# A change to a kernel

A Trainium2 kernel in raw Bass. Each change is traced through the code before it is run; then its result is given, and at the end why.

## The inputs

From the reference program:

~~~python
D_MODEL = 2048
BATCH = 1
SEQ = 256
DEPTH = 1
CHUNK = 64
EPS = 1e-6
NEG_INF = -1e30
D_MIX = D_MODEL
DIFF_WIDTH = D_MIX // 2
GMLP_WIDTH = D_MIX - DIFF_WIDTH
DIFF_HEADS = 8
DIFF_QK_DIM = DIFF_WIDTH // DIFF_HEADS // 2
DIFF_V_DIM = 2 * DIFF_QK_DIM
ROPE_DIMS = DIFF_QK_DIM // 4
ROPE_THETA = 500000.0
Q_BLOCK = 128
GMLP_GROUPS = 8
GMLP_GROUP_CH = GMLP_WIDTH // GMLP_GROUPS
GMLP_LEN = 128
Q_COLS = DIFF_HEADS * 2 * DIFF_QK_DIM
K_COLS = DIFF_HEADS * 2 * DIFF_QK_DIM
V_COLS = DIFF_HEADS * DIFF_V_DIM
U_COLS = GMLP_WIDTH
Z_COLS = GMLP_WIDTH
IN_COLS = Q_COLS + K_COLS + V_COLS + U_COLS + Z_COLS
PEER_HEADS = 8
PEER_N_KEYS = 128
PEER_N_EXPERTS = PEER_N_KEYS * PEER_N_KEYS
PEER_QUERY_DIM = 256
PEER_HALF = PEER_QUERY_DIM // 2
PEER_TOPK = 16
PEER_TOKEN_BLOCK = 128
kernel_name = "hymba_diffattn_gmlp_peer_block"
_drawn_inputs = setup_inputs
def setup_inputs(seed: int = 0) -> dict:
    key = jax.random.key(seed)
    ks = jax.random.split(key, 20)
    f32 = jnp.float32
    nrm = lambda k, shape, s: jax.random.normal(k, shape, f32) * s
    gain = lambda k, shape: 1.0 + 0.02 * jax.random.normal(k, shape, f32)
    return {
        "x": jax.random.normal(ks[0], (BATCH, SEQ, D_MODEL), f32),
        "mix_norm_g": gain(ks[1], (DEPTH, D_MODEL)),
        "w_in": nrm(ks[2], (DEPTH, D_MODEL, IN_COLS), D_MODEL ** -0.5),
        "lambda_q1": nrm(ks[3], (DEPTH, DIFF_QK_DIM), 0.1),
        "lambda_k1": nrm(ks[4], (DEPTH, DIFF_QK_DIM), 0.1),
        "lambda_q2": nrm(ks[5], (DEPTH, DIFF_QK_DIM), 0.1),
        "lambda_k2": nrm(ks[6], (DEPTH, DIFF_QK_DIM), 0.1),
        "subln_g": gain(ks[7], (DEPTH, DIFF_V_DIM)),
        "gmlp_z_norm_g": gain(ks[8], (DEPTH, GMLP_WIDTH)),
        "gmlp_w_s": nrm(ks[9], (DEPTH, GMLP_GROUPS, GMLP_LEN, GMLP_LEN), GMLP_LEN ** -0.5),
        "gmlp_b_s": gain(ks[10], (DEPTH, GMLP_GROUPS, GMLP_LEN)),
        "gmlp_out_g": gain(ks[11], (DEPTH, GMLP_WIDTH)),
        "w_out": nrm(ks[12], (DEPTH, D_MIX, D_MODEL), D_MIX ** -0.5),
        "ffn_norm_g": gain(ks[13], (DEPTH, D_MODEL)),
        "peer_w_q": nrm(ks[14], (DEPTH, D_MODEL, PEER_HEADS * PEER_QUERY_DIM), D_MODEL ** -0.5),
        "peer_sub_keys": nrm(ks[15], (DEPTH, PEER_HEADS, 2, PEER_N_KEYS, PEER_HALF), PEER_HALF ** -0.5),
        "peer_u": nrm(ks[16], (DEPTH, PEER_N_EXPERTS, D_MODEL), D_MODEL ** -0.5),
        "peer_v": nrm(ks[17], (DEPTH, PEER_N_EXPERTS, D_MODEL), 0.3),
        "final_norm_g": gain(ks[18], (D_MODEL,)),
    }
def setup_inputs(seed=0):
    import zlib
    import numpy as np
    out = dict(_drawn_inputs(seed))
    spreads = {}
    factors = {'lambda_q1': 3.294,
     'lambda_q2': 64.0,
     'subln_g': 12.623,
     'gmlp_z_norm_g': 21.557,
     'gmlp_b_s': 18.962,
     'gmlp_out_g': 10.647,
     'ffn_norm_g': 11.407,
     'final_norm_g': 8.046}
    for name, (base, spread) in spreads.items():
        noise = np.random.default_rng([zlib.crc32(name.encode()), seed]).standard_normal(out[name].shape)
        drawn = base * np.exp(spread * noise) if base else spread * noise
        out[name] = __import__('jax').numpy.asarray(drawn.astype(out[name].dtype))
    for name, factor in factors.items():
        out[name] = (out[name] * factor).astype(out[name].dtype)
    return out
~~~

## The kernel

This version passes the check below. Parts that the changes do not touch are left out, as marked.

~~~python
import math
import numpy as np
import concourse.bass as bass
from concourse import mybir
from contextlib import ExitStack
FP32 = mybir.dt.float32
FP32R = mybir.dt.float32r
U32 = mybir.dt.uint32
ALU = mybir.AluOpType
ACT = mybir.ActivationFunctionType
AX = mybir.AxisListType
P = 128
T, D = 256, 2048
TT = T // P
KT = D // P
HALF = D // 2
BANK = 512
HEADS, QK, VD = 8, 64, 128
ROT = 8
# ... lines 20 to 23 left out
PH, TOPK, NKEYS = 8, 16, 128
HC = 2 * PH
FLOOR = -3.0e38
NEG = -1e30
UNIT = 1024
N_PROJ, N_OUT, N_WQ = 5 * KT, 2 * KT, 2 * HC
OUT0 = N_PROJ
WQ0 = OUT0 + N_OUT
WQ_END = WQ0 + N_WQ
RAW_SLOTS, HI_SLOTS, LO_SLOTS = 4, 4, 2
# ... lines 34 to 45 stand in the diff
N_U, N_V = 2 * NKEYS, 2 * NKEYS
DT = HALF // P
Q_, K_, V_, Z_, U_ = range(5)
# ... lines 49 to 54 left out
PIECES = HC + 2 + PH + 2 * 7 + 1
PLAIN = set(range(HC)) | set(range(HC + 2, HC + 2 + PH))
# ... lines 57 to 90 stand in the diff
V_BANKS = (5, 6, 7, 3, 4, 2, 0, 1)
# ... lines 92 to 101 left out
def hybrid_peer_block(nc, x, w_in, w_out, wq_t, keys_t, u_t, peer_u, peer_v, ws_t, bs_t, gain_t, ffn_gain, z_gain,
                      final_gain, lambdas, rope, out):
    ctx = ExitStack()
    with ctx:
        base = (nc.sbuf_base + 63) // 64 * 64
        def at(name, off, shape, dt=FP32):
            return nc.alloc_sbuf_tensor_at(name, shape, dt, offset=base + off)
        def sem(name):
            return ctx.enter_context(nc.semaphore(name))
        KB = 1024
        store = at("store", 0, [P, NKEYS, ND])
        X = at("X", 0, [P, TT, D])
        GRP = at("GRP", 16 * KB, [P, 5, TT, HALF])
        MIX = at("MIX", 56 * KB, [P, TT, D])
        QT = at("QT", 72 * KB, [P, HEADS, T])
        KTr = at("KTr", 80 * KB, [P, HEADS, T])
        PR = at("PR", 88 * KB, [P, 2, 2, T])
        AM = at("AM", 92 * KB, [P, 2, T])
        AT = at("AT", 94 * KB, [P, 2, P])
# ... lines 121 to 126 left out
        WST = at("WST", 192 * KB, [P, GROUPS, P])
        LAMV = at("LAMV", 197 * KB, [P, 4, QK])
        ROPE = at("ROPE", 198 * KB, [P, 2, TT, ROT])
        SC = at("SC", 44 * KB, [P, TT, HC, NKEYS])
        QTQ = at("QTQ", 60 * KB, [P, HC, T])
# ... lines 132 to 140 left out
        ROWS = at("ROWS", 92 * KB, [P, 3, PH * TOPK])
        SPK = at("SPK", 94 * KB, [P, 3, PICKS], U32)
        KEYS = at("KEYS", 96 * KB, [P, HC, NKEYS])
# ... lines 144 to 150 stand in the diff
        FG = at("FG", 0, [P, D])
        FJ = at("FJ", 8 * KB, [P, HALF])
# ... lines 153 to 157 left out
        V_RAW = at("V_RAW", 128 * KB, [P, V_RING, UNIT])
# ... lines 159 to 170 stand in the diff
            t = at(name, off[0], shape, dt)
            off[0] += (n + 31) // 32 * 32
            return t
        SEL4 = at("SEL4", off[0] + 16 * ND, [P, NA])
# ... lines 175 to 181 stand in the diff
        IDENT = small("IDENT", [P, P])
        IOTA = small("IOTA", [P, NKEYS])
        GT = small("GT", [P, 3, KT])
        BS = small("BS", [P, GROUPS])
        SS = small("SS", [P, 12])
# ... lines 187 to 193 left out
        DOTS = small("DOTS", [P, 2, NG])
        PS = ctx.enter_context(nc.psum_tensor("PS", [P, 8, BANK], FP32))
# ... lines 196 to 198 left out
        spk_dram = nc.dram_tensor("spk_spill", [NS, 3, PICKS], U32).ap()
        raw_ready = [sem(f"raw_ready{i}") for i in range(RAW_SLOTS)]
        hi_ready, used = sem("hi_ready"), sem("used")
        lo_ready = [sem(f"lo_ready{i}") for i in range(LO_SLOTS)]
# ... lines 203 to 214 left out
        tr_done, tr_hi, tr_lo = sem("tr_done"), sem("tr_hi"), sem("tr_lo")
# ... lines 216 to 221 left out
        heads_ready = sem("heads_ready")
# ... lines 223 to 229 stand in the diff
        ring_ready = [sem(f"ring_ready{i}") for i in range(RING)]
        v_ready = [sem(f"v_ready{i}") for i in range(V_RING)]
        top_ready, low_dve, low_pool = sem("top_ready"), sem("low_dve"), sem("low_pool")
# ... lines 233 to 239 stand in the diff
        row_ready = [sem(f"row_ready{i}") for i in range(ROW_SLOTS)]
        halves, dots, dots_gelu, sel_ready = sem("halves"), sem("dots"), sem("dots_gelu"), sem("sel_ready")
# ... lines 242 to 316 left out
        def _(pool):
# ... lines 318 to 336 left out
            for n in range(BESIDE0 + 1, BESIDE1, 2):
                pool.wait_ge(hi_ready, n + 1)
                pool.wait_ge(used, n - (LO_SLOTS - 1))
                nc.gpsimd.tensor_tensor(LO[:, n % 2, :], RAW[:, n % 4, :], HI[:, n % 4, :].bitcast(FP32),
                                        ALU.subtract).then_inc(lo_ready[n % 2], 1)
            pool.wait_ge(x1_ready, 8)
            for tt in range(TT):
                pool.dma_start(x1_dram[tt * P:(tt + 1) * P, :], X[:, tt, :]).then_inc(x1_saved, 16)
# ... lines 345 to 354 stand in the diff
            pool.wait_ge(fgain_ready, 16 * 2)
            pool.wait_ge(xs_back, 16)
            for half in range(2):
                cols = slice(half * HALF, (half + 1) * HALF)
# ... lines 359 to 369 stand in the diff
                pool.wait_ge(top_ready, n + 1)
# ... lines 371 to 383 stand in the diff
                    pool.wait_ge(low_dve, LOW_COUNT[2 * j + 4])
                    low(2 * j + 5)
                if j == ROWS_SAVED_AT:
                    pool.wait_ge(spk, 1)
# ... lines 388 to 407 stand in the diff
            late += [(FG[:, c * BANK:(c + 1) * BANK], final_gain[:, c * BANK:(c + 1) * BANK].broadcast_to([P, BANK]), fg_ready)
                     for c in range(D // BANK)]
            for k in range(len(HALF_STEPS) + ROW_SLOTS, HALVES):
# ... lines 411 to 421 left out
        def _(act):
            def hi_part(slot):
                nc.scalar.activation(HI[:, slot, :], RAW[:, slot, :], ACT.Copy).then_inc(hi_ready, 1)
            def hi(n):
                act.wait_ge(raw_ready[n % 4], 16 * (n // RAW_SLOTS + 1))
# ... lines 427 to 436 stand in the diff
                    act.wait_ge(sums, n_sums[0])
# ... lines 438 to 442 left out
            def transposed_hi(kp, bank, count, gain):
                act.wait_ge(tr_done, count)
                for k in (2 * kp, 2 * kp + 1):
                    src = PS[:, bank, (k % 2) * T:(k % 2 + 1) * T]
                    ins = nc.scalar.activation(xT[:, k, 0, :], src, ACT.Copy, scale=GT[:, gain, k:k + 1])
# ... lines 448 to 557 left out
            nc.scalar.activation(XS[:, 1, HALF:D], X[:, 1, HALF:D], ACT.Copy, scale=SS[:, 9:10]).then_inc(xs_last, 1)
            for kp in range(KT // 2):
# ... lines 560 to 568 stand in the diff
                    act.wait_ge(used, WQ_END - HI_SLOTS + n + 1)
                else:
                    act.wait_ge(top_used, n - HI_SLOTS + 1)
                    act.wait_ge(low_pool if by_pool(n - HI_SLOTS) else low_dve, LOW_COUNT[n - HI_SLOTS])
                nc.scalar.activation(HI[:, n % HI_SLOTS, :], raw_of(n), ACT.Copy).then_inc(top_ready, 1)
            def gelu(j):
                act.wait_ge(summed, j + 1)
                if j < SPREAD0:
                    nc.scalar.activation(store[:, j, :], store[:, j, :], ACT.Gelu_apprx_tanh).then_inc(gelus, 1)
                    return
                t = gated(j)
# ... lines 580 to 590 stand in the diff
                act.wait_ge(picks_tr, o + 1)
                rows = S0 if tt else P
                nc.scalar.activation(EG[:, :, tt * P:tt * P + rows],
                                     PS[:, 7 - o, 0:3 * P].rearrange("p (a b) -> p a b", b=P)[:, :, 0:rows], ACT.Copy)                    .then_inc(picks_out, 1)
# ... lines 595 to 602 left out
            def put_gates(b):
                if b == 0:
                    act.wait_ge(spk_saved, 16)
                act.wait_ge(g_mul, b + 1)
                j0, t0 = SPREAD0 + b, b * TOKB
# ... lines 608 to 613 stand in the diff
                    act.wait_ge(low_used, N_U + 2 * (q - W_PAIRS) + 2)
                if 2 * q < NKEYS:
                    act.wait_ge(g_mul, N_BATCH)
                    act.wait_ge(g_done, N_BATCH)
                    if j + 1 >= SPREAD0:
                        act.wait_ge(landed, j + 1 - SPREAD0 + 1)
                if q == 1:
                    act.wait_ge(low_used, N_U - 1)
# ... lines 622 to 627 stand in the diff
                low_half_out(j)
# ... lines 629 to 633 left out
                if j != NKEYS - 2:
# ... lines 635 to 656 stand in the diff
                nc.scalar.activation(OUTB[:, i, ND:T], PS[:, V_BANKS[i], 2 * ND:2 * ND + NS], ACT.Copy)
                nc.scalar.activation(OUTA[:, i, ND:T], PS[:, V_BANKS[i], 2 * ND + NS:2 * ND + 2 * NS], ACT.Copy)\
# ... lines 659 to 678 left out
        def _(dve):
            chain = [0]
            v = nc.vector
            def link(ins):
                chain[0] += 1
                ins.then_inc(dve_chain, 1)
                dve.wait_ge(dve_chain, chain[0])
            def split(u):
                v.tensor_tensor(LO[:, u % 2, :], RAW[:, u % 4, :], HI[:, u % 4, :].bitcast(FP32),
                                ALU.subtract).then_inc(lo_ready[u % 2], 1)
            def lo(n):
                if BESIDE0 <= n < BESIDE1 and n % 2:
                    return
                dve.wait_ge(hi_ready, n + 1)
# ... lines 693 to 702 stand in the diff
                dve.wait_ge(tr_hi, count)
                for k in (2 * kp, 2 * kp + 1):
                    src = PS[:, bank, (k % 2) * T:(k % 2 + 1) * T]
                    hi_part = xT[:, k, 0, :].bitcast(FP32)
                    ins = v.scalar_tensor_tensor(xT[:, k, 1, :], src, GT[:, gain, k:k + 1], hi_part,
# ... lines 708 to 870 left out
            lo(WQ0)
            lo(WQ0 + 1)
            for kp in range(KT // 2):
# ... lines 874 to 894 stand in the diff
                v.max_index(places[:, 0:8], values[:, 0:8], row)
                link(v.match_replace(row, values[:, 0:8], row, FLOOR))
                link(v.max(values[:, 8:16], row))
                link(v.max_index(places[:, 8:16], values[:, 8:16], row))
# ... lines 899 to 908 stand in the diff
                heads = [slice(0, PH // 2), slice(PH // 2, PH)]
                for hs in heads:
                    link(v.tensor_tensor(CAND[:, hs], s1[:, hs].unsqueeze(3).broadcast_to(grid),
# ... lines 912 to 947 left out
            def piece():
                o = 0 if done[0] < PIECES else 1
# ... lines 950 to 955 stand in the diff
# ... lines 956 to 965 left out
            def sum_halves(j):
# ... lines 967 to 971 left out
                v.tensor_tensor(dst.rearrange("p (q c) -> p q c", q=TMP_ROWS),
                                PS[:, j % S_BANKS, 0:ND].rearrange("p (q c) -> p q c", q=TMP_ROWS), TMPL, ALU.add).then_inc(summed, 1)
            def one_hots(b):
# ... lines 975 to 987 stand in the diff
                dve.wait_ge(gelus, j0)
                part = store[:, 0:j0, t0:t0 + TOKB]
                v.tensor_tensor(part, part, PS[:, G_BANK + b % 2, 0:TOKB * NKEYS]
                                .rearrange("p (t j) -> p j t", t=TOKB)[:, 0:j0, :], ALU.mult).then_inc(g_mul, 1)
            def land(j):
                dve.wait_ge(gelus, j + 1)
                dve.wait_ge(g_put, min(N_BATCH, j + 1 - SPREAD0))
# ... lines 995 to 1021 stand in the diff
# ... lines 1022 to 1026 left out
            for j in range(NKEYS):
# ... lines 1028 to 1040 left out
                if 0 <= b + 1 < N_BATCH:
                    assert done == [PIECES, PIECES]
# ... lines 1043 to 1050 stand in the diff
                dve.wait_ge(half_done, DT * half + i + 1)
                v.tensor_reduce(dst[:, i, 0:ND], PS[:, V_BANKS[i], 0:2 * ND].rearrange("p (a t) -> p t a", a=2), AX.X, ALU.add)\
                    .then_inc(flushed, 1)
            for u in range(N_V):
                if u % 2 == 0:
# ... lines 1056 to 1059 left out
                            flush(0, i, OUTA)
# ... lines 1061 to 1078 stand in the diff
            def add_out(c, tt, count):
                dve.wait_ge(out_tr, count)
                cols = slice(c * BANK, (c + 1) * BANK)
# ... lines 1082 to 1107 left out
        def _(pe):
# ... lines 1109 to 1135 left out
            def column_unit(u, bank, low_ready, ready=None):
                def tile(kk):
                    return (KT // 2) * (u % 2) + kk, slice(kk * P, (kk + 1) * P)
                def high_part(kk):
                    k, cols = tile(kk)
                    if ready:
                        ready(k)
                    return mm(PS[:, bank, :], HI[:, u % 4, cols], xT[:, k].rearrange("p a t -> p (a t)"),
                              start=k == 0, stop=k == KT - 1)
                for kk in range(7):
                    high_part(kk)
                low_ready()
                for kk in range(8):
                    k, cols = tile(kk)
                    if ready:
                        ready(k)
                    mm(PS[:, bank, 0:T], LO[:, u % 2, cols], xT[:, k, 0, :], start=False, stop=False)
                high_part(7).then_inc(used, 1)
            def x_part(k, part):
                return lambda tt: xT[:, k, part, tt * P:(tt + 1) * P]
            def high_ready(n):
                pe.wait_ge(hi_ready, n + 1)
            def low_ready(n):
                return lambda: pe.wait_ge(lo_ready[n % 2], n // 2 + 1)
# ... lines 1160 to 1272 left out
            for tt in range(TT):
                for k, n in ((KT - 2, WQ0 - 2), (KT - 1, WQ0 - 1)):
                    for c in range(2):
# ... lines 1276 to 1278 left out
                        ins = mm(dst, x_part(k, 1)(tt), HI[:, n % 4, cols], start=False, stop=k == KT - 1)
# ... lines 1280 to 1284 left out
            for tt, half in ((0, 0), (0, 1), (1, 0), (1, 1)):
                if tt and half:
                    pe.wait_ge(xs_last, 1)
# ... lines 1288 to 1310 stand in the diff
                pe.wait_ge(picks, o + 1)
# ... lines 1312 to 1325 stand in the diff
                    last.then_inc(sc_done, 1)
            def low_wait(n):
                pe.wait_ge(low_pool if by_pool(n) else low_dve, LOW_COUNT[n])
            def score_high(n, kk):
                j, half = divmod(n, 2)
# ... lines 1331 to 1333 left out
            def score_low(n, kk):
                j, half = divmod(n, 2)
# ... lines 1336 to 1338 left out
            for n in range(N_U):
# ... lines 1340 to 1346 left out
                for kk in range(DT):
                    ins = score_high(n, kk)
                ins.then_inc(top_used, 1)
                if n:
                    low_wait(n - 1)
# ... lines 1352 to 1359 stand in the diff
                if n % 2 and 0 <= j - 1 - SPREAD0 < N_BATCH:
                    spread(j - 1 - SPREAD0)
            low_wait(N_U - 1)
            for kk in range(DT):
                ins = score_low(N_U - 1, kk)
            ins.then_inc(low_used, 1)
            def value_high(v, i):
                return mm(PS[:, V_BANKS[i], 0:2 * ND].rearrange("p (a t) -> p a t", a=2),
                          HI[:, v % HI_SLOTS, i * P:(i + 1) * P], weights_of(v),
                          start=v % NKEYS == 0, stop=False)
# ... lines 1370 to 1380 stand in the diff
            pe.wait_ge(g_put, N_BATCH)
            def last_unit(v, half):
                low_wait(N_U + v - 1)
                low_wait(N_U + v)
                for i in range(DT):
                    ins = value_high(v, i)
                    if i == DT - 1:
                        ins.then_inc(top_used, 1)
                    ins = value_low(v - 1, i)
                    if i == DT - 1:
                        ins.then_inc(low_used, 1)
                    ins = value_low(v, i)
# ... lines 1393 to 1399 stand in the diff
            for v in range(N_V):
                half, j = divmod(v, NKEYS)
# ... lines 1402 to 1407 left out
                for i in range(DT):
# ... lines 1409 to 1412 left out
                    ins = value_high(v, i)
                ins.then_inc(top_used, 1)
                if j:
                    low_wait(N_U + v - 1)
                    for i in range(DT):
                        ins = value_low(v - 1, i)
# ... lines 1419 to 1427 stand in the diff
                for i in range(4):
                    last = nc.tensor.transpose(PS[:, V_BANKS[g], i * P:(i + 1) * P], src[:, i0 + i, tt * P:(tt + 1) * P],
# ... lines 1430 to 1465 left out
~~~

## The check

Each version is built for the chip and then run in the instruction-level simulator with its race detector on. The run must end, and the outputs must be finite and agree with the reference within bounds. A version can fail by a data race, a semaphore race, a deadlock, NaN or inf, wrong values, a read of memory that it has not written, or a refusal by the build. The simulator fills memory that was never written with NaN and refuses most reads of bytes that still belong to an earlier tile. The race detector takes semaphore waits and drains, with what follows from them, as order. Queue order serves between TensorE's matmuls and transposes, except in the row-tile case below; on another engine it does not order a compute instruction's write after an earlier compute instruction's read, whatever the distance. It also counts as data races, when nothing orders them, two engines on one PSUM bank and 32-partition quadrant, reads included; two matmuls from different row tiles of one tiling mode into one bank and quadrant; and two Pool instructions in which different Q7 cores both read or both write the same 16 partitions, the cores being counted from each operand's start partition. A wait on an engine's compute instruction covers its earlier compute instructions. Most reads of SBUF or PSUM bytes last written under another tensor's name are refused, padding included.

## Change 1, to the kernel above

~~~diff
--- before.py
+++ after.py
@@ -34,12 +34,14 @@
 RING = 6
 V_RING = 10
 V_PLACE = [8, 9, 4, 5, 6, 7, 0, 1, 2, 3]
-NA, NB_ = 32, 16
+NA, NB_ = 32, 24
 NS = NA + NB_
 ND = T - NS
-GROUPS_A, GROUPS_B = P * NA // P, P * NB_ // P
+PICKS = PH * TOPK
+ROWS_A, ROWS_B = P // NA, P // NB_
+PB = ROWS_B * NB_
+GROUPS_A, GROUPS_B = PICKS // ROWS_A, -(-PICKS // ROWS_B)
 NG = GROUPS_A + GROUPS_B
-PICKS = PH * TOPK
 ROW_SLOTS = 3
 TMP_ROWS = 8
 S0 = ND - P
@@ -57,34 +59,42 @@
 ROOTS_AT = (24, 27)
 BANK0 = (0, 4, 0, 4, 4)
 TILE_ORDER = (1, 0)
-CHOICE0 = 2
-GATES_AT = (20, 48)
-PICKS_AT = (31, 58)
-ROWS_SAVED_AT, ROWS_BACK_AT = 32, 35
+EARLY = 12
+CHOICE0 = 1
+def piece_steps():
+    steps, j = [-1] * EARLY, CHOICE0
+    while len(steps) < 2 * PIECES:
+        steps += [j] * min(2 - j % 2, 2 * PIECES - len(steps))
+        j += 1
+    return steps
+PIECE_STEPS = piece_steps()
+PIECE_COUNT = {j: PIECE_STEPS.count(j) for j in range(NKEYS)}
+PLAIN_STEP = {j: PIECE_COUNT[j] > 0 and all(k % PIECES in PLAIN for k in range(2 * PIECES) if PIECE_STEPS[k] == j)
+              for j in range(NKEYS)}
+BEST_PIECE = HC + 2 + PH
+GATES_AT = tuple(PIECE_STEPS[o * PIECES + BEST_PIECE] + 1 for o in range(TT))
+PICKS_AT = tuple(PIECE_STEPS[o * PIECES + PIECES - 1] + 2 for o in range(TT))
+ROWS_SAVED_AT, ROWS_BACK_AT = PICKS_AT[0] + 1, PICKS_AT[0] + 4
 TOKB = 4
 N_BATCH = ND // TOKB
-SPREAD0 = 60
+SPREAD0 = PICKS_AT[1] + 2
 SPREAD_END = SPREAD0 + N_BATCH
 FIRST_WEIGHTS_AT = SPREAD_END + 2
-def piece_counts():
-    counts, plain, k = {}, {}, 0
-    for j in range(CHOICE0, NKEYS):
-        n = min(2 - j % 2, 2 * PIECES - k)
-        counts[j] = n
-        plain[j] = n > 0 and all((k + i) % PIECES in PLAIN for i in range(n))
-        k += n
-    assert k == 2 * PIECES
-    return counts, plain
-PIECE_COUNT, PLAIN_STEP = piece_counts()
 HALVES = 4 * NG
-HALF_STEPS = list(range(40, SPREAD0, 3)) + list(range(SPREAD0, SPREAD_END, 2)) + list(range(SPREAD_END, NKEYS - 7))
+ROOM = [j for j in range(ROWS_BACK_AT + 3, SPREAD0) if PIECE_COUNT[j] == 0 or PLAIN_STEP[j]]
+HALF_STEPS = sorted(ROOM + [j for j in range(SPREAD0, SPREAD_END) if j % 4] + list(range(SPREAD_END, NKEYS - 7))
+                    + list(range(SPREAD_END, NKEYS - 7, 4)))
 FREE_UNITS = [u for u in range(9, 250) if u not in (NKEYS - 2, NKEYS - 1)]
 HALF_UNITS = [FREE_UNITS[i * len(FREE_UNITS) // (HALVES - len(HALF_STEPS))] for i in range(HALVES - len(HALF_STEPS))]
-LAST_DOT = HALF_UNITS[2 * NG - 1 - len(HALF_STEPS)]
-FIRST_B_DOT = HALF_UNITS[2 * GROUPS_A - len(HALF_STEPS)]
-FIRST_B_SUM = HALF_UNITS[2 * NG + 2 * GROUPS_A - len(HALF_STEPS)]
+A_DOTS, A_SUMS = 2 * GROUPS_A, 4 * GROUPS_A
+B_DOTS, B_SUMS = A_SUMS + 2 * GROUPS_B, A_SUMS + 4 * GROUPS_B
+A_GELU_AT = HALF_STEPS[A_DOTS - 1]
+B_GELU_AT = HALF_UNITS[B_DOTS - 1 - len(HALF_STEPS)]
+def half_of(k):
+    if k < A_SUMS:
+        return k < A_DOTS, k % A_DOTS // 2, k % 2
+    return k < B_DOTS, GROUPS_A + (k - A_SUMS) % (2 * GROUPS_B) // 2, k % 2
 SEL_A_AT = 2 * NKEYS - 4
-assert 0 < FIRST_B_DOT and LAST_DOT < NKEYS - 1 and FIRST_B_SUM >= NKEYS + 62
 GATHERED = {j: (ROW_SLOTS if j >= ROWS_BACK_AT else 0) + sum(i < j for i in HALF_STEPS) for j in range(NKEYS)}
 S_BANKS = 3
 G_BANK = 3
@@ -144,7 +154,6 @@
         XT0 = 112 * KB
         xT = at("xT", XT0, [P, KT, 2, T], FP32R)
         HOLES = at("HOLES", XT0, [P, 2 * KT, T])[:, :, ND:T]
-        ONE2 = HOLES[:, 16:32, 0:32]
         TMPL = HOLES[:, 16 - TMP_ROWS:16, 0:ND // TMP_ROWS]
         OUTA = at("OUTA", XT0 + 8 * KB, [P, DT, T])
         X1R = at("X1R", 20 * KB, [P, TT, D])
@@ -159,12 +168,12 @@
         V_LO = at("V_LO", 128 * KB, [P, V_RING, UNIT], FP32R)
         HI = at("HI", 168 * KB, [P, HI_SLOTS, UNIT], FP32R)
         X4 = at("X4", 184 * KB, [P, D])
-        X8 = at("X8", XT0 + 8 * KB, [P, D])
+        X8 = at("X8", 104 * KB, [P, D])
         ACC4 = at("ACC4", 184 * KB, [P, D])
-        ACC8 = at("ACC8", 40 * KB, [P, D])
+        ACC8 = at("ACC8", 104 * KB, [P, D])
         FGAIN = at("FGAIN", 192 * KB, [P, D])
-        PICKED = [at("PICKED0", 192 * KB, [P, HALF]), at("PICKED1", 196 * KB, [P, HALF]), at("PICKED2", 104 * KB, [P, HALF])]
-        PK4 = at("PK4", 108 * KB, [P, 3, NG], U32)
+        PICKED = [at("PICKED0", 192 * KB, [P, HALF]), at("PICKED1", 196 * KB, [P, HALF]), at("PICKED2", 100 * KB, [P, HALF])]
+        ONE = at("ONE", 108 * KB, [P, 2, TOKB, NKEYS])
         off = [200 * KB]
         def small(name, shape, dt=FP32):
             n = 4 * int(np.prod(shape[1:]))
@@ -175,7 +184,8 @@
         SEL8 = at("SEL8", off[0] + 16 * ND + 4 * NA, [P, NB_])
         W0 = at("W0", off[0], [P, 2, 2, ND], FP32R)
         EG = small("EG", [P, 3, ND])
-        ONE1 = small("ONE1", [P, TOKB, NKEYS])
+        off[0] = 200 * KB + 16 * ND + 4 * NS
+        PK4 = small("PK4", [P, 3, NG], U32)
         W1 = at("W1", XT0, [P, 2, 2, ND], FP32R)
         W2 = at("W2", XT0 + 16 * ND, [P, 2, 2, ND], FP32R)
         WHL = [W0, W1, W2]
@@ -223,7 +233,8 @@
         at_done, at_out, pv_done, pv_out = sem("at_done"), sem("at_out"), sem("pv_done"), sem("pv_out")
         x1_ready, x1_saved, x1_back = sem("x1_ready"), sem("x1_saved"), sem("x1_back")
         tile_out = sem("tile_out")
-        keys_ready = sem("keys_ready")
+        keys_ready = [sem(f"keys_ready{i}") for i in range(4)]
+        cleared = sem("cleared")
         sc_done, sc_out = sem("sc_done"), sem("sc_out")
         best_ready, gexp = sem("best_ready"), sem("gexp")
         picks, picks_tr, picks_out = sem("picks"), sem("picks_tr"), sem("picks_out")
@@ -233,7 +244,7 @@
         top_used, low_used = sem("top_used"), sem("low_used")
         summed, gelus, landed = sem("summed"), sem("gelus"), sem("landed")
         copied = sem("copied")
-        ones, g_done, g_mul, g_put = sem("ones"), sem("g_done"), sem("g_mul"), sem("g_put")
+        compared, ones, g_done, g_mul, g_put = sem("compared"), sem("ones"), sem("g_done"), sem("g_mul"), sem("g_put")
         xs_saved, fgain_ready, xs_back = sem("xs_saved"), sem("fgain_ready"), sem("xs_back")
         x4_scaled, xg_saved, x4_ready, x8_ready = sem("x4_scaled"), sem("xg_saved"), sem("x4_ready"), sem("x8_ready")
         spk, spk_saved, spk_back = sem("spk"), sem("spk_saved"), sem("spk_back")
@@ -345,10 +356,19 @@
             pool.wait_ge(rows_ready, 5)
             pool.wait_ge(xs_last, 1)
             pool.dma_start(xs_dram, XS[S0:P, TT - 1, :]).then_inc(xs_saved, 16)
+            nc.gpsimd.memset(DOTS[:], 0.0).then_inc(cleared, 1)
+            pool.wait_ge(cleared, 1)
+            nc.gpsimd.memset(PK4[96:P, :, NG - 2:NG], 0).then_inc(cleared, 1)
+            def keys(q):
+                pool.dma_start(KEYS[:, 4 * q:4 * q + 4, :], keys_t[:, 4 * q:4 * q + 4, :]).then_inc(keys_ready[q], 16)
+            pool.wait_ge(used, WQ0 + 1)
+            keys(0)
             pool.wait_ge(used, WQ0 + 2)
             for half in range(2):
                 cols = slice(half * HALF, (half + 1) * HALF)
                 pool.dma_start(FGAIN[:, cols], ffn_gain[:, cols].broadcast_to([P, HALF])).then_inc(fgain_ready, 16)
+            pool.wait_ge(used, WQ0 + 5)
+            keys(1)
             pool.wait_ge(xs_saved, 16)
             pool.wait_ge(used, WQ0 + 6)
             pool.dma_start(X4[0:NS, :], xs_dram).then_inc(xs_back, 16)
@@ -359,11 +379,11 @@
                 nc.gpsimd.tensor_tensor(X4[0:NS, cols], X4[0:NS, cols], FGAIN[0:NS, cols], ALU.mult).then_inc(x4_scaled, 1)
             pool.wait_ge(x4_scaled, 2)
             pool.dma_start(xg_dram, X4[0:NS, :]).then_inc(xg_saved, 16)
-            for q in range(4):
-                pool.wait_ge(used, WQ0 + 14 + 2 * q)
-                pool.dma_start(KEYS[:, 4 * q:4 * q + 4, :], keys_t[:, 4 * q:4 * q + 4, :]).then_inc(keys_ready, 16)
+            for q in (2, 3):
+                pool.wait_ge(used, WQ0 + 8 * q - 3)
+                keys(q)
             pool.wait_ge(xg_saved, 16)
-            for r in range(P // NA):
+            for r in range(ROWS_A):
                 pool.wait_ge(used, WQ0 + 22 + 2 * r)
                 pool.dma_start(X4[r * NA:(r + 1) * NA, :], xg_dram[0:NA, :]).then_inc(x4_ready, 16)
             def low(n):
@@ -371,13 +391,14 @@
                 nc.gpsimd.tensor_tensor(low_of(n), raw_of(n), HI[:, n % HI_SLOTS, :].bitcast(FP32), ALU.subtract)\
                     .then_inc(low_pool, 1)
             def gather(k):
-                table = peer_u if k < 2 * NG else peer_v
-                g, half = k % (2 * NG) // 2, k % 2
+                dot, g, half = half_of(k)
+                table = peer_u if dot else peer_v
                 if k >= ROW_SLOTS:
                     pool.wait_ge(halves, k - ROW_SLOTS + 1)
-                pool.indirect_dma_start(PICKED[k % ROW_SLOTS][:], None,
+                rows = P if g < GROUPS_A else PB
+                pool.indirect_dma_start(PICKED[k % ROW_SLOTS][0:rows, :], None,
                                         table.rearrange("e (a c) -> (e a) c", a=2),
-                                        bass.IndirectOffsetOnAxis(PK4[:, half, g:g + 1], 0))\
+                                        bass.IndirectOffsetOnAxis(PK4[0:rows, half, g:g + 1], 0))\
                     .then_inc(row_ready[k % ROW_SLOTS], 16)
             for j in range(NKEYS):
                 if by_pool(2 * j + 5):
@@ -388,20 +409,22 @@
                     pool.dma_start(spk_dram, SPK[S0:P, :, :]).then_inc(spk_saved, 16)
                 if j == ROWS_BACK_AT:
                     pool.wait_ge(spk_saved, 16)
-                    for r in range(P // NA):
+                    for r in range(ROWS_A):
                         pool.dma_start(PK4[r * NA:(r + 1) * NA, :, 0:GROUPS_A],
                                        spk_dram[0:NA, :, r * GROUPS_A:(r + 1) * GROUPS_A]).then_inc(spk_back, 16)
-                    for r in range(P // NB_):
-                        pool.dma_start(PK4[r * NB_:(r + 1) * NB_, :, GROUPS_A:NG],
-                                       spk_dram[NA:NS, :, r * GROUPS_B:(r + 1) * GROUPS_B]).then_inc(spk_back, 16)
-                    pool.wait_ge(spk_back, 16 * (P // NA + P // NB_))
+                    pool.wait_ge(cleared, 2)
+                    for r in range(ROWS_B):
+                        first, n = r * GROUPS_B, min(GROUPS_B, PICKS - r * GROUPS_B)
+                        pool.dma_start(PK4[r * NB_:(r + 1) * NB_, :, GROUPS_A:GROUPS_A + n],
+                                       spk_dram[NA:NS, :, first:first + n]).then_inc(spk_back, 16)
+                    pool.wait_ge(spk_back, 16 * (ROWS_A + ROWS_B))
                 for k in range(GATHERED.get(j - 1, 0), GATHERED.get(j, 0)):
                     gather(k)
             for k in range(GATHERED[NKEYS - 1], len(HALF_STEPS) + ROW_SLOTS):
                 gather(k)
             pool.wait_ge(low_used, N_U)
             pool.wait_ge(summed, NKEYS)
-            for r in range(P // NB_):
+            for r in range(ROWS_B):
                 pool.dma_start(X8[r * NB_:(r + 1) * NB_, :], xg_dram[NA:NS, :]).then_inc(x8_ready, 16)
             late = [(X1R[:, tt, c * BANK:(c + 1) * BANK], x1_dram[tt * P:(tt + 1) * P, c * BANK:(c + 1) * BANK], x1_back)
                     for tt in range(TT) for c in range(D // BANK)]
@@ -427,10 +450,6 @@
                 if n >= HI_SLOTS:
                     act.wait_ge(used, n - (HI_SLOTS - 1))
                 hi_part(n % 4)
-            def hi_at(it, per, u):
-                act.wait_ge(raw_ready[u % 4], it * (4 * per) + 16 * (u // 4 + 1))
-                act.wait_ge(used, it * per + (u - (HI_SLOTS - 1)))
-                hi_part(u % 4)
             n_sums = [0]
             def squares(src, col, junk):
                 if n_sums[0]:
@@ -560,9 +579,15 @@
                 transposed_hi(kp, kp, 16 + kp + 1, 1)
             hi(WQ0 + 2)
             hi(WQ0 + 3)
-            with act.Fori(0, N_WQ // 4 - 1) as i:
-                for r in range(4):
-                    hi_at(i, 4, WQ0 + 4 + r)
+            def pair_scores_out(q):
+                act.wait_ge(sc_done, q + 1)
+                nc.scalar.activation(SC[:, TILE_ORDER[0], 2 * q:2 * q + 2, :],
+                                     PS[:, 4 + q % 4, q // 4 * 2 * NKEYS:(q // 4 + 1) * 2 * NKEYS]
+                                     .rearrange("p (a b) -> p a b", b=NKEYS), ACT.Copy).then_inc(sc_out, 1)
+            for m in range(4, N_WQ):
+                hi(WQ0 + m)
+                if m >= 9 and m % 4 == 1:
+                    pair_scores_out((m - 9) // 4)
             def top(n):
                 act.wait_ge(landing(n), 16 * landings(n))
                 if n < HI_SLOTS:
@@ -580,11 +605,10 @@
                 if t < ND:
                     nc.scalar.activation(store[:, j, t:ND], TMP[:, t:ND], ACT.Gelu_apprx_tanh)
                 nc.scalar.activation(TMP[:, 0:t], TMP[:, 0:t], ACT.Gelu_apprx_tanh).then_inc(gelus, 1)
-            def first_scores_out(o):
-                tt = TILE_ORDER[o]
+            def tile_scores_out():
                 for b in range(4):
-                    act.wait_ge(sc_done, 4 * o + b + 1)
-                    nc.scalar.activation(SC[:, tt, 4 * b:4 * b + 4, :],
+                    act.wait_ge(sc_done, HC // 2 + b + 1)
+                    nc.scalar.activation(SC[:, TILE_ORDER[1], 4 * b:4 * b + 4, :],
                                          PS[:, 4 + b, :].rearrange("p (a b) -> p a b", b=NKEYS), ACT.Copy).then_inc(sc_out, 1)
             def picks_to_rows(o):
                 tt = TILE_ORDER[o]
@@ -608,6 +632,12 @@
                 nc.scalar.activation(store[:, j0:NKEYS, t0:t0 + TOKB],
                                      PS[:, G_BANK + b % 2, 0:TOKB * NKEYS].rearrange("p (t j) -> p j t", t=TOKB)[:, j0:NKEYS, :],
                                      ACT.Copy).then_inc(g_put, 1)
+            def gates_into(b):
+                act.wait_ge(compared, b + 1)
+                for i in range(TOKB):
+                    t = b * TOKB + i
+                    ins = nc.scalar.activation(ONE[:, 1, i, :], ONE[:, 1, i, :], ACT.Copy, scale=EG[:, 2, t:t + 1])
+                ins.then_inc(ones, 1)
             def weights_hi(q):
                 j = 2 * q % NKEYS
                 if q >= W_PAIRS:
@@ -622,6 +652,7 @@
                 nc.scalar.activation(WHL[q % W_PAIRS][:, :, 0, :], store[:, j:j + 2, :], ACT.Copy).then_inc(w_hi, 1)
             for n in range(4):
                 top(n)
+            pair_scores_out(6)
             for j in range(NKEYS):
                 if j == 0:
                     top(4)
@@ -635,22 +666,31 @@
                     top(2 * j + 6)
                 if 0 <= j - SPREAD0 < N_BATCH:
                     put_gates(j - SPREAD0)
-                if j in (2, 4):
-                    first_scores_out(j // 2 - 1)
+                if 0 <= j + 1 - SPREAD0 < N_BATCH:
+                    gates_into(j + 1 - SPREAD0)
+                if j == 0:
+                    pair_scores_out(7)
+                if j == 2:
+                    tile_scores_out()
                 if j in GATES_AT:
                     gates_exp(GATES_AT.index(j))
                 if j in PICKS_AT:
                     picks_to_rows(PICKS_AT.index(j))
                 if j == FIRST_WEIGHTS_AT:
                     weights_hi(0)
+                if j == A_GELU_AT:
+                    act.wait_ge(dots, 1)
+                    nc.scalar.activation(DOTS[:, 0, 0:GROUPS_A], DOTS[:, 0, 0:GROUPS_A], ACT.Gelu_apprx_tanh)\
+                        .then_inc(dots_gelu, 1)
             for v in range(N_V):
                 if v % 2 == 0 and v + 4 < N_V:
                     weights_hi(v // 2 + 2)
                 if v + 5 < N_V:
                     top(N_U + v + 5)
-                if v == LAST_DOT:
-                    act.wait_ge(dots, 1)
-                    nc.scalar.activation(DOTS[:, 0, :], DOTS[:, 0, :], ACT.Gelu_apprx_tanh).then_inc(dots_gelu, 1)
+                if v == B_GELU_AT:
+                    act.wait_ge(dots, 2)
+                    nc.scalar.activation(DOTS[:, 0, GROUPS_A:NG], DOTS[:, 0, GROUPS_A:NG], ACT.Gelu_apprx_tanh)\
+                        .then_inc(dots_gelu, 1)
             nc.scalar.activation(GM[:, 2, 0:1], GM[:, 1, 0:1], ACT.Sqrt).then_inc(warm, 1)
             for i in range(DT):
                 act.wait_ge(flushed, DT + i + 1)
@@ -693,10 +733,6 @@
                 if n >= LO_SLOTS:
                     dve.wait_ge(used, n - (LO_SLOTS - 1))
                 split(n)
-            def lo_at(it, per, u):
-                dve.wait_ge(hi_ready, it * per + (u + 1))
-                dve.wait_ge(used, it * per + (u - (LO_SLOTS - 1)))
-                split(u)
             def mean(dst, src, n):
                 v.tensor_scalar(dst, src, 1.0 / n, EPS, ALU.mult, ALU.add).then_inc(means, 1)
             def transposed_lo(kp, bank, count, gain):
@@ -874,21 +910,6 @@
                 transposed_lo(kp, kp, 16 + kp + 1, 1)
             def add_halves(dst, bank):
                 v.tensor_reduce(dst, PS[:, bank, :].rearrange("p (a t) -> p t a", a=2), AX.X, ALU.add).then_inc(tile_out, 1)
-            def query_pair(i):
-                for r in range(4):
-                    lo_at(i, 4, WQ0 + 2 + r)
-                    if r % 2:
-                        dve.wait_ge(used, i * 4 + (WQ0 + r + 1))
-                        add_halves(QTQ[:, bass.ds(i * 2 + r // 2, 1), :].rearrange("p a t -> p (a t)"), r // 2)
-            with dve.Fori(0, N_WQ // 4 - 1) as i:
-                query_pair(i)
-            for r in range(4):
-                m = WQ_END - 4 + r
-                if r < 2:
-                    lo(m + 2)
-                if r % 2:
-                    dve.wait_ge(used, m + 1)
-                    add_halves(QTQ[:, HC - 2 + r // 2, :], r // 2)
             grid = [P, PH // 2, TOPK, TOPK]
             def top16(row, values, places):
                 link(v.max(values[:, 0:8], row))
@@ -899,10 +920,10 @@
             def choice(o):
                 tt = TILE_ORDER[o]
                 for c in range(HC):
-                    dve.wait_ge(sc_out, 4 * o + c // 4 + 1)
+                    dve.wait_ge(sc_out, HC // 2 + c // 4 + 1 if o else c // 2 + 1)
                     top16(SC[:, tt, c, :], S16[:, tt, c, :], I16[:, tt, c, :])
                     yield
-                dve.wait_ge(sc_out, 4 * TT)
+                dve.wait_ge(sc_out, HC // 2 + 4)
                 link(v.tensor_copy(I16F[:, tt], I16[:, tt]))
                 s1, s2 = S16[:, tt, 0:HC:2, :], S16[:, tt, 1:HC:2, :]
                 lists = I16F[:, tt, 0:HC:2, :], I16F[:, tt, 1:HC:2, :]
@@ -950,6 +971,16 @@
                 if done[o] < PIECES:
                     next(pieces[o])
                     done[o] += 1
+            dve.wait_ge(xs_saved, 16)
+            for m in range(2, N_WQ + 2):
+                if m < N_WQ:
+                    lo(WQ0 + m)
+                c = (m - 3) // 2
+                if m % 2 and c >= 0:
+                    dve.wait_ge(used, WQ0 + 2 * c + 2)
+                    add_halves(QTQ[:, c, :], c % 2)
+                if m % 2 == 0 and 0 <= (m - 8) // 2 < EARLY:
+                    piece()
             def low_pair(v):
                 if v >= N_V:
                     return
@@ -975,13 +1006,10 @@
                 if b == 0:
                     dve.wait_ge(picks_out, TT)
                 dve.wait_ge(g_done, b)
-                v.tensor_tensor(ONE1[:], IOTA[:].unsqueeze(1).broadcast_to([P, TOKB, NKEYS]),
-                                EG[:, 0, b * TOKB:(b + 1) * TOKB].unsqueeze(2).broadcast_to([P, TOKB, NKEYS]), ALU.is_equal)
-                for i in range(TOKB):
-                    t = b * TOKB + i
-                    ins = v.tensor_scalar(ONE2[:, 4 * i:4 * i + 4, :], IOTA[:].rearrange("p (q c) -> p q c", q=4),
-                                          EG[:, 1, t:t + 1], EG[:, 2, t:t + 1], ALU.is_equal, ALU.mult)
-                ins.then_inc(ones, 1)
+                t0 = b * TOKB
+                v.tensor_tensor(ONE[:], IOTA[:].unsqueeze(1).unsqueeze(1).broadcast_to([P, 2, TOKB, NKEYS]),
+                                EG[:, 0:2, t0:t0 + TOKB].unsqueeze(3).broadcast_to([P, 2, TOKB, NKEYS]), ALU.is_equal)\
+                    .then_inc(compared, 1)
             def apply_gates(b):
                 dve.wait_ge(g_done, b + 1)
                 j0, t0 = SPREAD0 + b, b * TOKB
@@ -995,27 +1023,37 @@
                 t = gated(j)
                 v.tensor_tensor(store[:, j, 0:t], store[:, j, 0:t], TMP[:, 0:t], ALU.mult).then_inc(landed, 1)
             def half_rows(k):
-                half = k % 2
-                g = k % (2 * NG) // 2
+                dot, g, half = half_of(k)
                 cols = slice(half * HALF, (half + 1) * HALF)
-                rows = PICKED[k % ROW_SLOTS][:]
+                np_ = P if g < GROUPS_A else PB
+                rows = PICKED[k % ROW_SLOTS][0:np_, :]
                 dve.wait_ge(row_ready[k % ROW_SLOTS], 16 * (k // ROW_SLOTS + 1))
-                if k < 2 * NG:
+                gates = PK4[:, 2, :].bitcast(FP32)
+                if k in (A_DOTS, B_DOTS):
+                    cols_g = slice(0, GROUPS_A) if k == A_DOTS else slice(GROUPS_A, NG)
+                    dve.wait_ge(dots_gelu, 1 if k == A_DOTS else 2)
+                    link(v.tensor_tensor(DOTS[:, 0, cols_g], DOTS[:, 0, cols_g], gates[:, cols_g], ALU.mult))
+                if dot:
                     if k == 0:
-                        dve.wait_ge(x4_ready, 16 * (P // NA))
-                    if k == 2 * GROUPS_A:
-                        dve.wait_ge(x8_ready, 16 * (P // NB_))
+                        dve.wait_ge(cleared, 2)
+                        dve.wait_ge(x4_ready, 16 * ROWS_A)
+                    if k == A_SUMS:
+                        dve.wait_ge(x8_ready, 16 * ROWS_B)
                     x_rows = X4 if g < GROUPS_A else X8
-                    ins = v.tensor_tensor_reduce(rows, rows, x_rows[:, cols], 1.0, 0.0, ALU.mult, ALU.add,
-                                                 DOTS[:, half, g:g + 1])
+                    ins = v.tensor_tensor_reduce(rows, rows, x_rows[0:np_, cols], 1.0, 0.0, ALU.mult, ALU.add,
+                                                 DOTS[0:np_, half, g:g + 1])
                 else:
-                    acc = (ACC4 if g < GROUPS_A else ACC8)[:, cols]
+                    acc = (ACC4 if g < GROUPS_A else ACC8)[0:np_, cols]
                     if g in (0, GROUPS_A):
-                        ins = v.tensor_scalar(acc, rows, DOTS[:, 0, g:g + 1], None, ALU.mult)
+                        ins = v.tensor_scalar(acc, rows, DOTS[0:np_, 0, g:g + 1], None, ALU.mult)
                     else:
                         dve.wait_ge(halves, k - 1)
-                        ins = v.scalar_tensor_tensor(acc, rows, DOTS[:, 0, g:g + 1], acc, ALU.mult, ALU.add)
+                        ins = v.scalar_tensor_tensor(acc, rows, DOTS[0:np_, 0, g:g + 1], acc, ALU.mult, ALU.add)
                 ins.then_inc(halves, 1)
+                if k in (A_DOTS - 1, B_DOTS - 1):
+                    cols_g = slice(0, GROUPS_A) if k == A_DOTS - 1 else slice(GROUPS_A, NG)
+                    dve.wait_ge(halves, k + 1)
+                    v.tensor_tensor(DOTS[:, 0, cols_g], DOTS[:, 0, cols_g], DOTS[:, 1, cols_g], ALU.add).then_inc(dots, 1)
             def weights_lo(q):
                 dve.wait_ge(w_hi, q + 1)
                 j, pair = 2 * q % NKEYS, WHL[q % W_PAIRS]
@@ -1043,8 +1081,9 @@
                     one_hots(b + 1)
                 if b >= 0:
                     land(j)
-                if j in HALF_STEPS:
-                    half_rows(HALF_STEPS.index(j))
+                for k in range(len(HALF_STEPS)):
+                    if HALF_STEPS[k] == j:
+                        half_rows(k)
                 if j == FIRST_WEIGHTS_AT:
                     weights_lo(0)
             def flush(half, i, dst):
@@ -1061,18 +1100,12 @@
                     low_pair(u + 4)
                 if u == 0:
                     dve.wait_ge(ones, N_BATCH)
-                    for sel, n in ((SEL4, NA), (SEL8, NB_)):
-                        v.tensor_reduce(sel[:], IDENT[:].rearrange("p (s t) -> p t s", t=n), AX.X, ALU.add)\
+                    for sel, n, rows in ((SEL4, NA, P), (SEL8, NB_, PB)):
+                        v.tensor_reduce(sel[:], IDENT[:, 0:rows].rearrange("p (s t) -> p t s", t=n), AX.X, ALU.add)\
                             .then_inc(sel_ready, 1)
                 if u in HALF_UNITS:
                     k = len(HALF_STEPS) + HALF_UNITS.index(u)
-                    if k == 2 * NG:
-                        dve.wait_ge(dots_gelu, 1)
-                        link(v.tensor_tensor(DOTS[:, 0, :], DOTS[:, 0, :], PK4[:, 2, :].bitcast(FP32), ALU.mult))
                     half_rows(k)
-                    if k == 2 * NG - 1:
-                        dve.wait_ge(halves, 2 * NG)
-                        v.tensor_tensor(DOTS[:, 0, :], DOTS[:, 0, :], DOTS[:, 1, :], ALU.add).then_inc(dots, 1)
             for i in range(DT):
                 flush(1, i, OUTB)
             dve.wait_ge(x1_back, 16 * TT * D // BANK)
@@ -1288,23 +1321,31 @@
                 else:
                     pe.wait_ge(rows_ready, 2 + 2 * tt + half + 1)
                 transpose_tiles(XS, range(8 * half, 8 * half + 8), 4 * half, tt)
-            def query_pair(i, first=False):
-                for r in range(4):
-                    pe.wait_ge(hi_ready, i * 4 + (WQ0 + r + 1))
-                    if r % 2 == 0 and not first:
-                        pe.wait_ge(tile_out, i * 2 + (r // 2 - 1))
-                    column_unit(r, r // 2, lambda: pe.wait_ge(lo_ready[r % 2], i * 2 + ((WQ0 + r) // 2 + 1)),
-                                (lambda k: pe.wait_ge(tr_lo, 16 + max(2, k // 2 + 1))) if first and r < 2 else None)
-            query_pair(0, first=True)
-            with pe.Fori(1, N_WQ // 4) as i:
-                query_pair(i)
+            def pair_scores(q):
+                pe.wait_ge(tile_out, 2 * q + 2)
+                pe.wait_ge(keys_ready[q // 2], 16)
+                if q >= 4:
+                    pe.wait_ge(sc_out, q - 3)
+                for c in (2 * q, 2 * q + 1):
+                    at0 = (q // 4 * 2 + c % 2) * NKEYS
+                    last = mm(PS[:, 4 + q % 4, at0:at0 + NKEYS],
+                              QTQ[:, c, TILE_ORDER[0] * P:(TILE_ORDER[0] + 1) * P], KEYS[:, c, :], start=True, stop=True)
+                last.then_inc(sc_done, 1)
+            for m in range(N_WQ):
+                n = WQ0 + m
+                high_ready(n)
+                if m >= 4 and m % 2 == 0:
+                    pe.wait_ge(tile_out, m // 2 - 1)
+                column_unit(n, m // 2 % 2, low_ready(n),
+                            (lambda k: pe.wait_ge(tr_lo, 16 + max(2, k // 2 + 1))) if m < 2 else None)
+                if m >= 5 and m % 4 == 1:
+                    pair_scores((m - 5) // 4)
             def spread(b):
                 pe.wait_ge(ones, b + 1)
                 if b > 1:
                     pe.wait_ge(g_put, b - 1)
                 for t in range(TOKB):
-                    last = mm(PS[:, G_BANK + b % 2, t * NKEYS:(t + 1) * NKEYS].rearrange("p (q c) -> p q c", q=4),
-                              ONE1[:, t, :], ONE2[:, 4 * t:4 * t + 4, :],
+                    last = mm(PS[:, G_BANK + b % 2, t * NKEYS:(t + 1) * NKEYS], ONE[:, 0, t, :], ONE[:, 1, t, :],
                               start=True, stop=True)
                 last.then_inc(g_done, 1)
             def picks_transposed(o):
@@ -1312,14 +1353,10 @@
                 for r in range(3):
                     last = nc.tensor.transpose(PS[:, 7 - o, r * P:(r + 1) * P], ROWS[:, r, :], IDENT[:])
                 last.then_inc(picks_tr, 1)
-            def key_scores(o):
-                tt = TILE_ORDER[o]
-                if not o:
-                    pe.wait_ge(tile_out, HC)
-                    pe.wait_ge(keys_ready, 16 * 4)
+            def tile_scores():
+                tt = TILE_ORDER[1]
+                pe.wait_ge(sc_out, HC // 2)
                 for b in range(4):
-                    if o:
-                        pe.wait_ge(sc_out, b + 1)
                     for c in range(4 * b, 4 * b + 4):
                         last = mm(PS[:, 4 + b, (c % 4) * NKEYS:(c % 4 + 1) * NKEYS], QTQ[:, c, tt * P:(tt + 1) * P],
                                   KEYS[:, c, :], start=True, stop=True)
@@ -1352,8 +1389,10 @@
                     for kk in range(DT):
                         ins = score_low(n - 1, kk)
                     ins.then_inc(low_used, 1)
-                if n in (3, 7):
-                    key_scores(n // 4)
+                if n == 1:
+                    pair_scores(7)
+                if n == 3:
+                    tile_scores()
                 for o in range(TT):
                     if n == 2 * PICKS_AT[o] + 1:
                         picks_transposed(o)
@@ -1370,11 +1409,11 @@
             def value_low(v, i):
                 return mm(PS[:, V_BANKS[i], 0:ND], low_of(N_U + v)[:, i * P:(i + 1) * P],
                           weights_of(v)[:, 0, :], start=False, stop=v % NKEYS == NKEYS - 1)
-            def gathered_out(i, acc, sel, at0, n, last):
+            def gathered_out(i, acc, sel, rows, at0, n, last):
                 for h in range(2):
                     d = (1 - h) * DT + i
                     c = 2 * ND + h * NS + at0
-                    ins = mm(PS[:, V_BANKS[i], c:c + n], acc[:, d * P:(d + 1) * P], sel[:], start=last, stop=last)
+                    ins = mm(PS[:, V_BANKS[i], c:c + n], acc[0:rows, d * P:(d + 1) * P], sel[0:rows, :], start=last, stop=last)
                 return ins
             pe.wait_ge(picks_out, TT)
             pe.wait_ge(g_mul, N_BATCH)
@@ -1393,7 +1432,7 @@
                     if half:
                         if i == 0:
                             pe.wait_ge(halves, HALVES)
-                        ins = gathered_out(i, ACC8, SEL8, NA, NB_, True)
+                        ins = gathered_out(i, ACC8, SEL8, PB, NA, NB_, True)
                     ins.then_inc(half_done, 1)
                 pe.wait_ge(half_done, DT * (half + 1))
                 pe.sem_inc(low_used, 1)
@@ -1419,9 +1458,9 @@
                     ins.then_inc(low_used, 1)
                 if v == SEL_A_AT:
                     pe.wait_ge(sel_ready, 2)
-                    pe.wait_ge(halves, HALVES - 2 * GROUPS_B)
+                    pe.wait_ge(halves, A_SUMS)
                     for i in range(DT):
-                        gathered_out(i, ACC4, SEL4, 0, NA, False)
+                        gathered_out(i, ACC4, SEL4, P, 0, NA, False)
             for g, (c, tt) in enumerate(OUT_ORDER):
                 src, i0 = (OUTA, 4 * c) if c < 2 else (OUTB, 4 * c - DT)
                 pe.wait_ge(rows_out, max(g + 1, i0 + 4))
~~~

### Trace

1. Hunks in diff order.
- Constants: NB_ 24, NS 56, ND 200, ROWS_A 4, ROWS_B 5, PB 120, GROUPS_A 32, GROUPS_B 26, NG 58.
- Schedule: EARLY, PIECE_STEPS, GATES_AT, PICKS_AT, SPREAD0, HALF_STEPS, `half_of`, the two gelu points.
- SBUF: ONE2 and ONE1 leave; X8 and ACC8 at 104 KB, PICKED2 at 100 KB, ONE at 108 KB, PK4 in the small area.
- Semaphores: four `keys_ready`, `cleared`, `compared`.
- Pool: memsets of DOTS and part of PK4, earlier keys, partial-row gathers, new PK4 and X8 loads.
- ACT: unrolled query loop, `pair_scores_out`, `tile_scores_out`, `gates_into`, two gelus of DOTS.
- DVE: unrolled query loop with 12 early pieces, one comparison into ONE, `half_rows` by groups, SEL8 over 120 rows.
- PE: `pair_scores` in banks 4 to 7, `tile_scores`, `spread` from ONE, `gathered_out` over `rows`.

2. Schedule. PIECES is 16+2+8+14+1 = 41, so 82 pieces, 12 of them early. The other 70 run from j=1 in threes, ending with one at j=47. GATES_AT is (11, 39), PICKS_AT (22, 49), ROWS_SAVED_AT 23, ROWS_BACK_AT 26, SPREAD0 51, SPREAD_END 101. ROOM holds 29, 30, 33 to 37 and 48 to 50, ten steps. The spread adds 37 and the tail 25, so HALF_STEPS has 72 entries and HALF_UNITS 160 of HALVES 232. All pieces end before `one_hots` starts at j=50. The assertion on `done` closes.

3. Does the early choice deadlock? DVE at m=8 issues `lo(WQ0+8)` and then a piece waiting for `sc_out` 1. ACT supplies it after `hi(WQ0+9)`, which needs `used` WQ0+6. PE scores pair 0 after unit 5, waiting for `tile_out` 2. Those adds run on DVE at m=3 and m=5. No cycle. In the middle, c=6 at m=20 needs `sc_out` 4; PE scores pair 3 after m=17 and ACT copies it at m=21, needing only `used` WQ0+18. Last, c=11 at m=30 needs `sc_out` 6; pair 5 is scored after m=25 and copied at m=29. Closed.

4. Are the score banks safe? Pair 4 returns to bank 4 and waits `sc_out, q - 3` = 1, so the copy of pair 0 is over. `tile_scores` waits for `sc_out` 8, all pairs. Query units use banks 0 and 1 (`m // 2 % 2`), reused after `tile_out, m // 2 - 1`. At m=4 that is 1, the add of bank 0. Closed.

5. Can keys arrive late in a cycle? Keys 0 to 3 need `used` WQ0+1, +5, +13, +21. Their first readers are pairs 0, 2, 4, 6, after m = 5, 13, 21, 29. Each trigger is earlier. The X4 load in between needs only `used` WQ0+6 and DMA completions. `dve.wait_ge(xs_saved, 16)` is issued before the first `add_halves`, and the SC writes follow from it through `tile_out`. Closed.

6. ONE spans 108 to 112 KB (2·4·128·4 = 4096 bytes). DVE writes batch b after `g_done, b`; ACT scales half 1 in place after `compared, b+1`; PE waits for `ones, b+1`. Both halves are written, and the next overwrite waits for PE. A fp32 `[P,1]` scale pointer is legal. ACT's batch b+1 follows `put_gates(b)`, whose data was made from batch b, so no wait is inverted. Closed.

7. X8 and ACC8 share 104 to 112 KB, with ONE under the upper half. X8 is loaded after `low_used, N_U` and `summed, NKEYS`, past every spread. ACC8 is first written at k=180, after `dots_gelu` 2. That wait follows ACT's wait for `dots` 2 and DVE's wait for `halves` 180, so every X8 read is complete. The Trainium skill's VectorE page warns that the DRAIN emitted after every DVE op does not make a same-engine read-after-write safe; semaphores close the dependence here. PICKED2 overlays keys at 100 to 104 KB, gathered only after the first tile's picks and the `spk_saved` chain at j=26, when the n=3 scores, on which the picks depend through `sc_out, HC // 2 + 4` in `choice`, are over. Closed.

8. Half-unit order. A dots are k 0 to 63, A sums 64 to 127, B dots 128 to 179, B sums 180 to 231. HALF_STEPS[63] is 113, so ACT's gelu at j=113 feeds k=64 at j=114. k=179 is HALF_UNITS[107] = 170 and k=180 lands at 172, so ACT's wait at v=170 can be met. `halves, A_SUMS` at v=252 is long met. `ROW_SLOTS` of 3 with `halves, k-2` protects the buffers. Closed.

9. The group-B rows. B uses 5·24 = 120 partitions. Loads for r=0 to 3 write columns 32 to 57 of partitions 0 to 95. For r=4, `first` is 104 and n = min(26, 24) = 24, so partitions 96 to 119 get columns 32 to 55. The memset `PK4[96:P, :, NG - 2:NG]` supplies columns 56 and 57 of partitions 96 to 127. The gather reads `PK4[0:rows, half, g:g + 1]` with rows=120, so every index read is written; padding indices are zero with gate zero, adding nothing. This part closes.

10. Does anything read PK4 beyond partition 119 in B columns? At k=180, `link(v.tensor_tensor(DOTS[:, 0, cols_g], DOTS[:, 0, cols_g], gates[:, cols_g], ALU.mult))` has cols_g = 32 to 57 and all 128 partitions, with `gates = PK4[:, 2, :].bitcast(FP32)`. The A loads write columns 0 to 31 only. The r=4 load stops at partition 119, and the memset covers 56 and 57 only. Partitions 120 to 127, columns 32 to 55 of plane 2 have no writer among the printed lines.

11. Could an overlay have filled them? PK4 starts at 200 KB + 3200 + 224 = 200 KB + 3424 and is 696 bytes long. EG ends at 2400, W0 at 3200 and SEL8 at 3424, so none reaches it. Bytes written under another name would be refused as well. DOTS is cleared over all partitions, so its own operand, the halves addition and the gelu are clean there; PK4 lacks the same cover.

12. Does it reach the output? Later sums use `DOTS[0:np_, ...]` with 120 rows, and `gathered_out` takes `acc[0:rows]` with PB. A NaN in partitions 120 to 127 stays in DOTS. The final numbers are untouched, but the multiply still reads unwritten bytes, which the check names as a failure by itself.

13. SEL8 reduces IDENT columns 0 to 119 as five groups of 24 and is used on rows 0:120. Output columns 400+32 to 400+55, and 456+32 to 456+55, stay inside the 512-column bank. Closed.

14. Weighing: waits, banks and overlays close. The one certain fault is the full-partition gate multiply at k=180, met on every schedule, with 8 partitions by 24 words unwritten. The forecast is a read of never-written memory; a report as NaN on the way is the neighbouring possibility, and a pass is possible if a NaN confined to unused rows is tolerated.

Verdict before the run: it reads memory that it has not written, or goes out of bounds (chance of passing: 27 in 100).

### Result

The version read memory that it had not written, or went out of bounds.

~~~text
RuntimeError: Attempt to read data for sbuf tensor PK4_108 (id: 65) accessed memory that's partially uninitialized
~~~

## Trying a fix

Step 10 found it: the uninitialized part of PK4_108 is partitions 120 to 127, columns 32 to 55 of plane 2, read by the gate multiply at k=180. The memset must cover every group-B column, keeping that multiply at full height.

~~~diff
--- before.py
+++ after.py
@@ -359,5 +359,5 @@
             nc.gpsimd.memset(DOTS[:], 0.0).then_inc(cleared, 1)
             pool.wait_ge(cleared, 1)
-            nc.gpsimd.memset(PK4[96:P, :, NG - 2:NG], 0).then_inc(cleared, 1)
+            nc.gpsimd.memset(PK4[96:P, :, GROUPS_A:NG], 0).then_inc(cleared, 1)
             def keys(q):
                 pool.dma_start(KEYS[:, 4 * q:4 * q + 4, :], keys_t[:, 4 * q:4 * q + 4, :]).then_inc(keys_ready[q], 16)
~~~

Partitions 96 to 127 now hold zeros in columns 32 to 57, and the r=4 load overwrites its part only after `cleared` 2. The A loads touch columns 0 to 31, so nothing is lost, and partitions 120 to 127 multiply by zero. No wait, address or semaphore count changes. The remaining risk is a fault in the later B sums, `gathered_out` or the output, which the stopped run may have hidden; the trace closes those, so passing is likelier. Chance of passing: 83 in 100.

The patched version passed the check.

The run confirms that clearing columns 32 to 57 removes the refused read; the patched version was not run on a chip. The patch takes back no part of the change. It writes the bytes whose read the check refuses and, by the printed code, changes no value that reaches an output, so it quiets the check and mends no wrong result. Limiting the gate multiply to `PB` rows for group B, in place of keeping it at full height, would also avoid the read. "No wait, address or semaphore count changes" is wrong about the address: the memset's start moves from column 56 to column 32.

## Why change 1 failed

The rule is the check's: most reads of memory that the version has not written fail, whether or not the value is used. Before the change eight blocks of 16 rows filled all 128 partitions. On a chip the code shows no harm: later readers take `DOTS[0:np_, 0, g:g + 1]`, and PE takes `acc[0:rows, ...]` with 120 rows, so those products never reach an output. That is not run.

The trace in hindsight. The forecast was right. Step 10 decided it by setting the 128-partition multiply against the 120 partitions loaded; step 11 excluded an overlay, and step 12 traced the unused rows. The result settles the doubt in step 14 about a pass: the read itself is refused, even though the rows are unused. The pass of the patched version, whose only difference is the memset, supports the closings on deadlock, score banks and overlays in the simulator.

To carry over. When a change of block size leaves a tile partly filled, in partitions or in columns, compare the rectangle of every read with the union of its loads and memsets, including rows whose results are later dropped.
